# A change to a kernel

A Trainium2 kernel in raw Bass. Each change is traced through the code before it is run; then its result is given, and at the end why.

## The inputs

From the reference program:

~~~python
D_MODEL = 1024
BATCH = 1
SEQ = 256
DEPTH = 1
CHUNK = 64
Q_BLOCK = 128
ATT_HEADS = 8
ATT_HEAD_DIM = 64
ATT_WIDTH = ATT_HEADS * ATT_HEAD_DIM
IDX_HEADS = 8
IDX_DIM = 64
TOPK_MAX = 256
REL_BUCKETS = 32
REL_MAX_DIST = 1024
CONV_CH = 512
CONV_WIDTH = 31
N_BRANCH = 2
PEER_HEADS = 8
N_KEYS = 128
N_EXPERTS = N_KEYS * N_KEYS
PEER_QDIM = 256
PEER_HALF = PEER_QDIM // 2
PEER_TOPK = 16
PEER_TOKEN_BLOCK = 128
PLE_DIM = 256
EPS = 1e-6
IN_WIDTHS = (ATT_WIDTH, ATT_WIDTH, ATT_WIDTH, IDX_HEADS * IDX_DIM, IDX_DIM, IDX_HEADS, 2 * CONV_CH, N_BRANCH * D_MODEL)
IN_TOTAL = 3 * ATT_WIDTH + IDX_HEADS * IDX_DIM + IDX_DIM + IDX_HEADS + 2 * CONV_CH + N_BRANCH * D_MODEL
CTX_LEN = 256
GRID_W = 64
D_MIX = D_MODEL
D_CONV = D_MIX // 2
D_RWKV = D_MIX - D_CONV
RWKV_HEAD = 64
RWKV_HEADS = D_RWKV // RWKV_HEAD
W_LORA = 64
A_LORA = 64
G_LORA = 128
N_DIR = 2
D_FF = ((8 * D_MODEL // 3 + 127) // 128) * 128
PROJ = 3 * D_CONV + 3 * D_RWKV + W_LORA + A_LORA + G_LORA
def setup_inputs(seed=0):
    out = dict(first_inputs(seed))
    for name, value in second_inputs(seed + 1).items():
        if name != "x":
            out[name + "_2"] = value
    return out
def setup_inputs(seed=0):
    import zlib
    import numpy as np
    out = dict(_drawn_inputs(seed))
    spreads = {}
    factors = {'rel_bias': 3.026,
     'b_gate': 5.868,
     'q_norm_g': 3.935,
     'k_norm_g': 4.287,
     'conv_ln_b': 3.869,
     'ple_norm_g': 6.212,
     'ctx_2': 8.0,
     'c_ctx_2': 8.0,
     'ada_b_2': 4.541,
     'rw_w0_2': 3.631,
     'rw_w_up_2': 8.0,
     'rw_a0_2': 2.868,
     'rw_k_k_2': 24.172,
     'rw_k_a_2': 8.0,
     'rw_ln_g_2': 5.931,
     'rw_ln_b_2': 64.0,
     'ffn_conv_b_2': 40.77,
     'norm2_g_2': 3.113}
    for name, (base, spread) in spreads.items():
        noise = np.random.default_rng([zlib.crc32(name.encode()), seed]).standard_normal(out[name].shape)
        drawn = base * np.exp(spread * noise) if base else spread * noise
        out[name] = __import__('jax').numpy.asarray(drawn.astype(out[name].dtype))
    for name, factor in factors.items():
        out[name] = (out[name] * factor).astype(out[name].dtype)
    return out
~~~

## The kernel

This version passes the check below. Parts that the changes do not touch are left out, as marked.

~~~python
from contextlib import ExitStack
import math
import numpy as np
import concourse.bass as bass
from concourse import mybir
F32 = mybir.dt.float32
U32 = mybir.dt.uint32
ALU = mybir.AluOpType
ACT = mybir.ActivationFunctionType
AX_X = mybir.AxisListType.X
P = 128
T = 256
TB = T // P
D = 1024
DC = D // P
# ... lines 16 to 23 left out
PH, NK, PK = 8, 128, 16
NSEL = PH * PK
QUARTERS = 4
HEADS = PH // QUARTERS
# ... lines 28 to 41 left out
RING = 8
GROUP = 2
# ... lines 44 to 131 left out
    tile("ctx_k", part(w, 0, DC, K20, 512))
# ... lines 133 to 150 left out
def build(nc, dram, out_dram):
# ... lines 152 to 154 left out
    tile_at = {name: i for i, (name, _, _) in enumerate(tiles)}
    with ExitStack() as ctx:
        sems = {}
        def S(name):
            if name not in sems:
                sems[name] = ctx.enter_context(nc.semaphore(name))
            return sems[name]
        def whole(handle, shape):
            return handle[tuple(slice(0, n) for n in shape)]
        def sb(name, shape, dt=F32):
            return whole(ctx.enter_context(nc.sbuf_tensor(name, shape, dt)), shape)
# ... lines 166 to 181 left out
        actT = sb("actT", [P, DC, T])
        normed = sb("normed", [P, TB, D])
        stat = sb("stat", [P, 80])
# ... lines 185 to 189 left out
        def K(name, p=P):
            at, n = KC[name]
            return const[0:p, at:at + n]
# ... lines 193 to 195 left out
        PS = whole(ctx.enter_context(nc.psum_tensor("psum", [P, 8, 512], F32)), [P, 8, 512])
        G = [PS[:, 2 * i:2 * i + 2, :].rearrange("p i n -> p (i n)") for i in range(2)]
        AUX = PS[:, 4:8, :]
# ... lines 199 to 247 left out
        dots, gelu, acts = [r.take(RING).rearrange("p (g n) -> p g n", n=GROUP) for _ in range(3)]
# ... lines 249 to 258 left out
        qpT = chunks(16)
# ... lines 260 to 262 left out
        keysT = r.take(2 * PH * NK).rearrange("p (g n) -> p g n", g=2 * PH)
        gbc = r.take(D)
        r = rest
        sc = [r.take(2 * PH * NK).rearrange("p (g n) -> p g n", g=2 * PH) for _ in range(TB)]
# ... lines 267 to 279 left out
        spread_e, spread_g = [r.take(HEADS * PK * QUADS) for _ in range(2)]
# ... lines 281 to 286 left out
        def scan_memory(full, r, free, beside=None):
# ... lines 288 to 345 left out
        ctx_m.tiles, ctx_m.wide, ctx_m.roots = ("ctx_k", "ctx_lora", "ctx_v"), G, G[0]
# ... lines 347 to 374 left out
        for i, (_, _, parts) in enumerate(tiles):
            n_parts[i % WSLOTS] += len(parts)
            landed_at.append(16 * n_parts[i % WSLOTS])
        def sp_weights(sp):
            for i, (name, width, parts) in enumerate(tiles):
# ... lines 380 to 390 left out
                if i >= WSLOTS:
                    sp.wait_ge(S("tile_done"), i - WSLOTS + 1)
# ... lines 393 to 397 left out
        def pe_tile(pe, name, buffer=True):
            i = tile_at[name]
            _, width, parts = tiles[i]
            pe.wait_ge(S(f"landed{i % WSLOTS}"), landed_at[i])
            if buffer and i >= 2:
                pe.wait_ge(S(f"freed{i % 2}"), i // 2)
            kc = parts[0][1]
            return ring[:, i % WSLOTS, 0:kc * width].rearrange("p (k n) -> p k n", n=width), G[i % 2]
        def pe_features(pe, name, act, n_chunks=4):
            w, out = pe_tile(pe, name)
            kc = w.shape[1]
            for c in range(n_chunks):
                for k in range(kc):
                    mm = nc.tensor.matmul(out[:, c * T:(c + 1) * T], w[:, k, c * P:(c + 1) * P], act[:, k, :],
                                          start=(k == 0), stop=(k == kc - 1))
            mm.then_inc(S("tile_done"), 1)
        def pe_tokens(pe, name, act):
# ... lines 415 to 420 left out
            mm.then_inc(S("tile_done"), 1)
        def product(eng, name, chunks=4):
            i = tile_at[name]
            eng.wait_ge(S("tile_done"), i + 1)
            return G[i % 2]
        def freed(name):
            return S(f"freed{tile_at[name] % 2}")
        def feat(ps, n=4):
            return ps[:, 0:n * T].rearrange("p (c t) -> p c t", c=n)
# ... lines 430 to 441 left out
        def act_norm(act, tag, src, dst, col, ready=(), gain=False):
            blocks = TB if tag == "n6" else 1
            for b in range(blocks):
                for name, v in ready:
                    act.wait_ge(S(name), v if blocks == 1 else b + 1)
                nc.scalar.activation(dst[:, b, :], src[:, b, :], ACT.Square,
                                     accum_out=stat[:, col + b:col + b + 1]).then_inc(S("norm_squares"), 1)
            act.wait_ge(S("norm_squares"), so_far(tag, TB, TB))
            nc.scalar.activation(stat[:, col + 2:col + 4], stat[:, col:col + 2], ACT.Sqrt, scale=1.0 / D,
                                 bias=K("eps")).then_inc(S("norm_root"), 1)
            if not gain:
                act.wait_ge(S("norm_recip"), so_far(tag, 1, 1))
                nc.scalar.activation(dst[:, 0, :], src[:, 0, :], ACT.Copy,
                                     scale=stat[:, col + 4:col + 5]).then_inc(S("normed_ok"), 1)
        def dve_norm(dve, steps, tag, src, dst, col, gain=None, ready=()):
            if tag != "n6":
                for name, v in ready:
                    dve.wait_ge(S(name), v)
                nc.vector.tensor_tensor_reduce(dst[:, 1, :], src[:, 1, :], src[:, 1, :], 1.0, 0.0, ALU.mult, ALU.add,
                                               stat[:, col + 1:col + 2]).then_inc(S("norm_squares"), 1)
            dve.wait_ge(S("norm_root"), so_far(tag, 1, 1))
            nc.vector.reciprocal(stat[:, col + 4:col + 6], stat[:, col + 2:col + 4]).then_inc(S("norm_recip"), 1)
# ... lines 464 to 509 left out
        def pe_project(pe):
            pe.wait_ge(S("const_in"), 16)
            pe.wait_ge(S("rel_in"), 32)
            nc.tensor.matmul(AUX[0:AH, 0, 0:3 * P], relb, onehot, start=True, stop=True).then_inc(S("rel_pe"), 1)
# ... lines 514 to 529 left out
            mm.then_inc(S("tile_done"), 1)
# ... lines 531 to 604 left out
        def act_first(act):
# ... lines 606 to 609 left out
            nc.scalar.copy(hbias, AUX[0:AH, 0, 0:3 * P]).then_inc(S("rel_cp"), 1)
# ... lines 611 to 614 left out
            nc.scalar.activation(sg, feat(product(act, "glu_g")), ACT.Sigmoid).then_inc(freed("glu_g"), 1)
            for g, name in enumerate(("q", "k")):
                nc.scalar.copy(qk[:, 2 * g:2 * g + 2, :], toks(product(act, name))).then_inc(freed(name), 1)
            act.wait_ge(freed("k"), tile_at["k"] // 2 + 1)
            act.wait_ge(freed("q"), tile_at["q"] // 2 + 1)
            nc.scalar.activation(qksq, qk, ACT.Square).then_inc(S("qk_sq"), 1)
            nc.scalar.copy(vtok, toks(product(act, "v"))).then_inc(freed("v"), 1)
            act.wait_ge(S("toep_pe"), 1)
            nc.scalar.copy(toep, AUX[:, :, :].rearrange("p i (h t) -> p (i h) t", h=2)).then_inc(S("toep_cp"), 1)
            act.wait_ge(S("qk_ss"), 1)
            nc.scalar.activation(qks, qks, ACT.Sqrt, scale=1.0 / HD, bias=K("eps")).then_inc(S("qk_rt"), 1)
            nc.scalar.copy(qiT, feat(product(act, "qi"))).then_inc(freed("qi"), 1)
            out = product(act, "kiwi")
            nc.scalar.copy(kiT, out[:, 0:T])
            nc.scalar.copy(wi, out[:, 512:512 + TB * AH].rearrange("p (b n) -> p b n", b=TB)).then_inc(freed("kiwi"), 1)
            act.wait_ge(freed("kiwi"), tile_at["kiwi"] // 2 + 1)
            act.wait_ge(freed("qi"), tile_at["qi"] // 2 + 1)
# ... lines 632 to 641 left out
            def gates_of(i):
# ... lines 643 to 646 left out
                ins.then_inc(freed(f"gate{i}"), 1)
# ... lines 648 to 650 left out
            nc.scalar.activation(lnr, AUX[:, 1, 0:T], ACT.Sqrt, bias=K("eps")).then_inc(S("cv_rt"), 1)
            nc.scalar.copy(silu_0, silu_c[:, 0, :]).then_inc(S("silu_c"), 1)
# ... lines 653 to 656 left out
            for b in range(TB):
# ... lines 658 to 663 left out
                nc.scalar.copy(prT[:, 0:m, :], AUX[:, 0:m // 4, :].rearrange("p i (h t) -> p (i h) t", t=P)).then_inc(
                    S("pt_cp"), 1)
                act.wait_ge(S("av_pe"), b + 1)
                nc.scalar.copy(attT[:, :, b * P:(b + 1) * P],
                               AUX[:, 0, :].rearrange("p (c t) -> p c t", c=4)).then_inc(S("av_cp"), 1)
        def dve_first(dve, st):
# ... lines 670 to 680 left out
            dve.wait_ge(freed("glu_g"), tile_at["glu_g"] // 2 + 1)
            nc.vector.tensor_tensor(upad[:, :, TAPS - 1:], ps, sg, ALU.mult).then_inc(freed("glu_a"), 1)
            dve.wait_ge(freed("glu_a"), tile_at["glu_a"] // 2 + 1)
# ... lines 684 to 704 left out
            nc.vector.tensor_scalar(kT, AUX[:, 2:4, :].rearrange("p i (c t) -> p (i c) t", t=T), C("k_g"), None,
                                    ALU.mult).then_inc(S("kT_cp"), 1)
            for b in range(TB):
# ... lines 708 to 720 left out
                hide = K("hide").rearrange("p (b t) -> p b t", b=TB)[:, b, 0:n]
# ... lines 722 to 731 left out
            st.link(nc.vector.tensor_tensor(ycv, ycv, AUX[:, 0:1, 0:T].to_broadcast([P, CC, T]), ALU.subtract))
# ... lines 733 to 759 left out
            for i in range(2):
                if i:
                    some(3)
                dve.wait_ge(freed("gate2"), tile_at["gate2"] // 2 + 1)
                dve.wait_ge(freed("gate3"), tile_at["gate3"] // 2 + 1)
                nc.vector.tensor_tensor(mixT[:, 4 * i:4 * i + 4, :], feat(product(dve, f"conv_out{i}")),
                                        gates[:, DC + 4 * i:DC + 4 * i + 4, :], ALU.mult).then_inc(
                                            freed(f"conv_out{i}"), 1)
            for i in range(2):
                some(3)
                nc.vector.tensor_tensor(ysq, feat(product(dve, f"att_out{i}")), gates[:, 4 * i:4 * i + 4, :],
                                        ALU.mult).then_inc(freed(f"att_out{i}"), 1)
                dve.wait_ge(freed(f"att_out{i}"), tile_at[f"att_out{i}"] // 2 + 1)
# ... lines 773 to 779 left out
        def add_product(dve, name, tag):
            for i in range(2):
                dst = xres[:, :, 512 * i:512 * (i + 1)]
                nc.vector.tensor_tensor(dst, toks(product(dve, f"{name}{i}")), dst, ALU.add).then_inc(
                    freed(f"{name}{i}"), 1)
        def wait_freed(eng, name):
            eng.wait_ge(freed(name), tile_at[name] // 2 + 1)
# ... lines 787 to 791 left out
        def pool_first(pool):
# ... lines 793 to 799 left out
            pool.dma_start(keysT, dram["keysT"]).then_inc(S("keys_in"), 16)
# ... lines 801 to 826 left out
        normed_rows = nc.dram_tensor("normed_rows", (T, D), F32, kind="Internal").ap()
        scratch = nc.dram_tensor("bias_rows", (AH, 3 * P), F32, kind="Internal").ap()
        PER_TURN = RING // GROUP
        TURNS = NSEL // RING
        GROUPS = PER_TURN * TURNS
        SUMS = AUX[:, 0:2, :]
        SUM_READS = 3
        assert TURNS * RING == NSEL and RING % QUADS == 0 and GROUP * 2 == QUADS
        def rows_ahead(b, t, g):
            return t * RING + (NSEL * b + g * GROUP)
        def turn_slots(b, t, first=0, count=RING):
            for k in range(first, first + count):
                n = NSEL * b + k
                yield k, n % RING, t * RING + n, t + n // RING + 1
# ... lines 841 to 852 stand in the diff
            n = HEADS * PK
            for j in range(QUADS):
                mm = nc.tensor.matmul(dst[QP * j:QP * (j + 1), :], K("ident_q"), src[:, n * j:n * (j + 1)],
                                      start=True, stop=True)
            mm.then_inc(S(f"spread_{what}"), 1)
        def pe_select(pe, b, quarter):
            for _ in range(SELECT_PIECES - 1):
                yield
            for what in "eg":
                pe_spread(pe, what, QUARTERS * b + quarter, SPREAD[what])
            yield
        def quad_row(b, g):
            if b == 0:
                return (normed, high)[g // 2][:, g % 2, :]
# ... lines 867 to 870 left out
        def pe_quads(pe):
            pe.wait_ge(S("last_tokens"), 16)
            pe.wait_ge(S("ckk_dve"), 3)
            for g in range(QUADS):
                if g >= 2:
                    pe.wait_ge(S("quads_cp"), g - 1)
                for i in range(2):
                    for j in range(QUADS):
                        mm = nc.tensor.matmul(G[g % 2][QP * j:QP * (j + 1), 512 * i:512 * (i + 1)],
                                              K("ident")[:, QP * g:QP * (g + 1)], quad_last[:, 512 * i:512 * (i + 1)],
                                              start=True, stop=True)
                        if i == 1:
                            mm.then_inc(S("quads_pe"), 1)
                yield
        def act_quads(act):
            product(act, "ctx_v")
            for g in range(QUADS):
                act.wait_ge(S("quads_pe"), QUADS * (QUADS if g == QUADS - 1 else g + 1))
                nc.scalar.copy(quad_row(1, g), G[g % 2]).then_inc(S("quads_cp"), 1)
                yield
        def act_quad_tokens(act, half):
            for j in range(QUADS):
                src = normed_rows[0:P].rearrange("(g t) d -> t g d", g=QUADS)
                act.dma_start((normed, high)[half][QP * j:QP * (j + 1), :, :], src[:, 2 * half:2 * half + 2, :]).then_inc(
                    S(f"quad_in{half}"), 16)
        def pe_queries(pe):
# ... lines 897 to 946 stand in the diff
            act.wait_ge(S("gate_sub"), QUARTERS * b + quarter + 1)
            nc.scalar.activation(tsc, tsc, ACT.Exp).then_inc(S("gate_exp"), 1)
            yield
        def dve_queries(dve, st, mod):
            wait_freed(dve, "mix_out0")
            wait_freed(dve, "mix_out1")
            dve.sem_inc(S("dve_mixed"), 1)
            dve.wait_ge(S("gbc_in"), 16)
            dve_norm(dve, st, "n2", xres, normed, 8, gain=gbc)
            copy_turned_plain(dve, "n2")
            for _ in mod:
                pass
            dve.wait_ge(S("ada_used"), 6 * DC)
            st.settle()
# ... lines 961 to 971 left out
        def copy_turned_plain(dve, tag):
            for i in (1, 3):
                dve.wait_ge(S("turn_pe"), so_far(tag, DC // 2, i + 1))
                nc.vector.tensor_copy(actT[:, 2 * i:2 * i + 2, :],
                                      aux[i].rearrange("p (c t) -> p c t", c=2)).then_inc(S("turn_dve"), 1)
        def dve_select(dve, st, b, quarter):
            heads = range(quarter * PH // QUARTERS, (quarter + 1) * PH // QUARTERS)
            n_h = len(heads)
            n_s = 2 * n_h
            scores = sc[b][:, 2 * heads[0]:2 * heads[-1] + 2, :]
            turn = QUARTERS * b + quarter
            dve.wait_ge(S("sc_cp"), TB * quarter + b + 1)
# ... lines 984 to 1004 left out
            for a in range(PK // 2):
                n = PK // (a + 1)
# ... lines 1007 to 1012 left out
            n = PK // 2
            st.run(nc.vector.tensor_tensor(cs[:, :, at:at + n], v[:, :, 0, n:PK],
                                           v[:, :, 1, 0:1].to_broadcast([P, n_h, n]), ALU.add))
            st.run(nc.vector.scalar_tensor_tensor(ci[:, :, at:at + n], ix[:, :, 0, n:PK], float(NK),
# ... lines 1017 to 1036 left out
            nc.vector.tensor_tensor(tsc, tsc, bc(gsum, P, n_h, PK), ALU.subtract).then_inc(S("gate_sub"), 1)
            for h in range(n_h):
                if h:
                    yield
                st.link(nc.vector.tensor_tensor(eq, K("iota").unsqueeze(1).to_broadcast([P, PK, NCAND]),
                                                bc(tposf[:, h, :], P, PK, NCAND), ALU.is_equal))
                st.link(nc.vector.tensor_tensor(eq, eq, ci[:, h:h + 1, :].to_broadcast([P, PK, NCAND]), ALU.mult))
                st.link(nc.vector.tensor_reduce(eif[:, h * PK:(h + 1) * PK], eq, AX_X, ALU.add))
            es = slice(heads[0] * PK, (heads[-1] + 1) * PK)
            n = n_h * PK
            quad = K("quad").unsqueeze(1).to_broadcast([P, n, QUADS])
            nc.vector.tensor_tensor(spread_e.rearrange("p (n g) -> p n g", g=QUADS), bc(eif, P, n, QUADS), quad,
                                    ALU.mult).then_inc(S("spread_e_in"), 1)
            if turn == 0:
                dve.wait_ge(S("spread_e"), 1)
                nc.vector.tensor_copy(eidx[:, b, es], FIRST["e"]).then_inc(S("eidx_ok"), 1)
            yield
            dve.wait_ge(S("gate_exp"), turn + 1)
            st.link(nc.vector.tensor_reduce(gsum, tsc, AX_X, ALU.add))
            st.link(nc.vector.reciprocal(gsum, gsum))
            st.link(nc.vector.tensor_tensor(tsc, tsc, bc(gsum, P, n_h, PK), ALU.mult))
# ... lines 1058 to 1062 left out
            if turn:
                dve.wait_ge(S("spread_e"), turn + 1)
                nc.vector.tensor_copy(eidx[:, b, es], SPREAD["e"]).then_inc(S("eidx_ok"), 1)
            dve.wait_ge(S("spread_g"), turn + 1)
            nc.vector.tensor_copy(gate[:, b, es], (SPREAD if turn else FIRST)["g"]).then_inc(S("gates_done"), 1)
            dve.wait_ge(S("gates_done"), turn + 1)
            yield
        def pool_rows(pool):
            for n in range(TB * NSEL):
                b, i = divmod(n, NSEL)
                if i % (NSEL // QUARTERS) == 0:
                    pool.wait_ge(S("eidx_ok"), QUARTERS * b + i // (NSEL // QUARTERS) + 1)
# ... lines 1075 to 1095 left out
        def act_group(act, b, t, g, count):
            act.wait_ge(S("dots_ok"), t * PER_TURN + (GROUPS * b + g + 1))
            nc.scalar.activation(gelu[:, g, 0:count], dots[:, g, 0:count], ACT.Gelu_apprx_tanh).then_inc(S("gelu_ok"), 1)
            if isinstance(t, int):
                act.wait_ge(S("gates_done"), QUARTERS * b + (t * RING + g * GROUP + count - 1) // (NSEL // QUARTERS) + 1)
            act.wait_ge(S("gelu_ok"), t * PER_TURN + (GROUPS * b + g + 1))
            for j in range(count):
                nc.scalar.activation(acts[:, g, j:j + 1], gelu[:, g, j:j + 1], ACT.Copy,
                                     scale=gate[:, b, bass.ds(t * RING + (g * GROUP + j), 1)]).then_inc(S("acts_ok"), 1)
            for k, pos, n, filled in turn_slots(b, t, g * GROUP, count):
                j = k - g * GROUP
                act.wait_ge(S("acts_ok"), rows_ahead(b, t, g) + j + 1)
                nc.scalar.activation(diag[:, pos, :], K("ident_q"), ACT.Copy,
# ... lines 1109 to 1122 left out
        def groups_of_rows(eng, group, b, first, last):
            while first < last:
                t, g = divmod(first, PER_TURN)
                if g or t == 0 or last - first < 2 * PER_TURN:
                    group(eng, b, t, g, GROUP)
                    first += 1
                else:
                    end = min(last // PER_TURN, TURNS - 1)
                    if group is act_group:
                        eng.wait_ge(S("gates_done"), TB * QUARTERS)
                    with eng.Fori(t, end) as i:
                        for g in range(PER_TURN):
                            group(eng, b, i, g, GROUP)
                    first = PER_TURN * end
        def pe_rows(pe, b, first, last):
            if first == 0:
# ... lines 1139 to 1145 stand in the diff
            half = P // 2
            for dst, src, i in ((slice(0, P), slice(0, P), 0), (slice(0, half), slice(half, P), 1), (slice(half, P), slice(0, half), 1)):
                x = xres[dst, b, 512 * i:512 * (i + 1)]
                nc.vector.tensor_tensor(x, x, SUMS[src, i, :], ALU.add).then_inc(S("sums_read"), 1)
        def act_ple(act):
            act_norm(act, "n3", xres, normed, 16, ready=[("sums_read", SUM_READS * TB)])
            copy_turned(act, "n3", aux, lambda c: C("ple_g", c), None, actT, 0)
            for i in range(2):
                nc.scalar.activation(sgate[:, :, 512 * i:512 * (i + 1)], toks(product(act, f"ple_gate{i}")),
                                     ACT.Sigmoid).then_inc(freed(f"ple_gate{i}"), 1)
        def dve_ple(dve, st):
            dve_norm(dve, st, "n3", xres, normed, 16, ready=[("sums_read", SUM_READS * TB)])
            copy_turned(dve, "n3", aux, lambda c: C("ple_g", c), None, actT, 1)
            for i in range(2):
# ... lines 1160 to 1164 left out
        def pe_ple(pe):
# ... lines 1166 to 1168 left out
            for i in range(2):
                pe_tokens(pe, f"ple_gate{i}", actT)
# ... lines 1171 to 1173 left out
        def act_ple_proj(act):
            for i in range(2):
                nc.scalar.copy(pproj[:, :, 512 * i:512 * (i + 1)], toks(product(act, f"ple_proj{i}"))).then_inc(
                    freed(f"ple_proj{i}"), 1)
                yield
            for g in range(2):
                act.wait_ge(S("gatebc_pe"), g + 1)
                nc.scalar.copy(gatebc[:, g, :], gate_bank(g)).then_inc(S("gatebc_ok"), 1)
                yield
        def pe_ple_proj(pe):
# ... lines 1184 to 1189 left out
            for g, first in enumerate((2 * DC, 5 * DC)):
                wait_freed(pe, f"ple_proj{g}")
                for c in range(DC):
                    mm = nc.tensor.matmul(gate_bank(g)[:, c * P:(c + 1) * P],
                                          modT[:, first + c, 0:1].to_broadcast([P, P]), K("ident"), start=True, stop=True)
                mm.then_inc(S("gatebc_pe"), 1)
                yield
        def gate_bank(g):
            return G[tile_at[f"ple_proj{g}"] % 2]
        NORMS = dict(x1=(0, 0, 0, "norm1_g"), ctx=(1, 0, 1, "norm1_g"), x2=(2, 3 * DC, 0, "norm2_g"))
        def sp_ctx(sp):
            wait_freed(sp, "mix_out1")
            act_load(sp, "lora", loraup, dram["lora_up"].rearrange("d p n -> p d n"))
            sp.wait_ge(S("sc_pe"), QUARTERS * TB)
# ... lines 1204 to 1208 left out
        def modulated(norm):
            g, first, n, _ = NORMS[norm]
# ... lines 1211 to 1224 left out
        class Solve:
            def __init__(self, eng, full):
                self.eng, self.t = eng, "x" if full else "c"
                self.events = dict(pe=pe_events(full), dve=dve_events(full), act=act_events(full))
            def sem(self, who):
                return S(f"{self.t}_{who}_solve")
# ... lines 1231 to 1234 left out
        def banks_of(full):
            return [PS[:, i:i + 2, :] for i in ((0, 2, 4, 6) if full else (0, 2, 6))]
# ... lines 1237 to 1243 left out
        def woven(pieces, steps, at):
            for k, _ in enumerate(pieces):
                if k in at:
                    next(steps)
        def pe_scan_common(pe, m, t):
# ... lines 1249 to 1253 left out
            for j in range(TB):
                for c in range(RC):
                    mm = nc.tensor.transpose(m.wide[1][:, j * 512 + c * P:j * 512 + (c + 1) * P],
                                             m.v[:, c, j * P:(j + 1) * P], K("ident"))
# ... lines 1258 to 1264 left out
        def head_rows(dst, src):
            for b in range(TB):
                for c in range(RC):
                    at = 2 * (RC * b + c)
                    mm = nc.tensor.matmul(dst[:, at:at + 2], src[:, c, b * P:(b + 1) * P], K("head_mean2"), start=True, stop=True)
            return mm
        def heads_over_rows(dst):
            for b in range(TB):
                for c in range(RC):
                    for h in range(2):
                        at = 2 * (RC * b + c) + h
                        mm = nc.tensor.matmul(dst[HD * h:HD * (h + 1), c * T + b * P:c * T + (b + 1) * P],
                                              per_head[:, at:at + 1].to_broadcast([P, HD]), K("ident"), start=True, stop=True)
            return mm
        def act_scan_common(act, m, t):
            yield
            act.wait_ge(S(t + "vt_pe"), 1)
            nc.scalar.copy(m.vtok, toks(m.wide[1])).then_inc(S(t + "vt_cp"), 1)
# ... lines 1283 to 1288 left out
        def dve_scan_common(dve, st, m, t):
# ... lines 1290 to 1305 left out
            nc.vector.tensor_tensor(m.kk, m.kk, feat(m.roots), ALU.mult).then_inc(S(t + "kk_dve"), 1)
# ... lines 1307 to 1345 left out
        def act_direction(act, m, t, d):
# ... lines 1347 to 1374 left out
            for i, dst in ((1, m.atok), (3, m.ktok)):
                act.wait_ge(S(t + "tok_pe"), 3 * d + i)
                nc.scalar.copy(dst, toks(m.wide[0])).then_inc(S(t + "tok_a"), 1)
# ... lines 1378 to 1515 left out
        def act_pair(act, m, t, d, j):
# ... lines 1517 to 1524 left out
            nc.scalar.copy(m.sX[:, :, :, 0:HD], m.atok[:, j, :].rearrange("p (q g n) -> p g q n", q=RC, g=2)).then_inc(
# ... lines 1526 to 1528 left out
            nc.scalar.copy(m.sX[:, :, :, HD:P], heads_of(bk[2], 256)).then_inc(sv_.sem("act"), 1)
            for n in range(SOLVE_LEVELS - 1):
                if n == 1:
                    sv_.wait("dve", pair, "V0")
                if n < SOLVE_LEVELS - 2:
                    sv_.wait("pe", pair, f"ST{n}")
                    nc.scalar.copy(m.sAT[:, (n + 1) % 2], heads_of(bk[0], 0)).then_inc(sv_.sem("act"), 1)
                sv_.wait("pe", pair, f"S{n}")
                nc.scalar.copy(m.sA[:, (n + 1) % 2], heads_of(bk[1], 0)).then_inc(sv_.sem("act"), 1)
# ... lines 1538 to 1540 left out
            nc.scalar.copy(m.sX[:, 1], four_of(bk[1][:, 1, :])).then_inc(sv_.sem("act"), 1)
            yield
            sv_.wait("dve", pair, "M")
            nc.scalar.copy(by_chunks(m.N, d, j), heads_of(PS[:, 0:2, :], 256)).then_inc(sv_.sem("act"), 1)
            yield
        def dve_pair(dve, st, m, t, d, j):
# ... lines 1547 to 1574 left out
            nc.vector.tensor_tensor(dst, dst, heads_of(PS[:, 0:2, :], 0), ALU.add).then_inc(sv_.sem("dve"), 1)
# ... lines 1576 to 1634 left out
        def pe_ctx_in(pe):
            pe.wait_ge(S("eidx_ok"), SPREAD_BEFORE)
            pe.wait_ge(S("gates_done"), SPREAD_BEFORE)
# ... lines 1638 to 1654 left out
            for name, n_chunks in (("ctx_k", 4), ("ctx_v", 4), ("ctx_lora", 1)):
                w, out = pe_tile(pe, name)
                for c in range(n_chunks):
                    for k in range(DC):
                        mm = nc.tensor.matmul(out[:, c * T:(c + 1) * T], w[:, k, c * P:(c + 1) * P], actT[:, k, :],
                                              start=(k == 0), stop=(k == DC - 1))
                        if c == n_chunks - 1 and k == DC - 1:
                            mm.then_inc(S("tile_done"), 1)
# ... lines 1663 to 1665 left out
        def act_ctx_in(act):
            act.wait_ge(S("mod_ok"), 1)
            act.wait_ge(S("tile_done"), tile_at["peer_q3"] + 1)
# ... lines 1669 to 1675 left out
            nc.scalar.copy(ctx_m.k, feat(product(act, "ctx_k"))).then_inc(freed("ctx_k"), 1)
            for _ in range(5):
                yield
            nc.scalar.copy(ctx_m.v, feat(product(act, "ctx_v"))).then_inc(freed("ctx_v"), 1)
# ... lines 1680 to 1682 left out
        def act_lora(act, m, t, name):
# ... lines 1684 to 1687 left out
            nc.scalar.copy(m.lora[64:P, 0, :], ps[64:P, 0:T]).then_inc(freed(name), 1)
        def dve_ctx_in(dve, st):
            dve.wait_ge(S("tile_done"), tile_at["peer_q3"] + 1)
# ... lines 1691 to 1722 left out
        def act_x_in(act):
# ... lines 1724 to 1726 left out
            def take(name, dst):
                nc.scalar.copy(dst, feat(product(act, name))).then_inc(freed(name), 1)
# ... lines 1729 to 1742 left out
        def dve_x_in(dve, st):
# ... lines 1744 to 1756 left out
            nc.vector.tensor_tensor(u, u, ps, ALU.mult).then_inc(freed("x_cx"), 1)
# ... lines 1758 to 1773 left out
        def pe_y(pe):
# ... lines 1775 to 1804 left out
            out_steps(pairs[TB * RC:]).then_inc(S("tile_done"), 1)
# ... lines 1806 to 1841 left out
        def act_y(act):
            act.wait_ge(S("gn_var"), 1)
            nc.scalar.activation(per_head, GV[:, 0:16], ACT.Sqrt, bias=K("gn_eps")).then_inc(S("gn_rt"), 1)
# ... lines 1845 to 1868 left out
        def add_gated(dve, st, name, gate_, temps):
            dve.wait_ge(S("gatebc_ok"), 2)
            for i in range(2):
                tmp = temps[i].rearrange("p c t -> p (c t)").rearrange("p (b n) -> p b n", b=TB)
                cols = slice(512 * i, 512 * (i + 1))
                nc.vector.tensor_tensor(tmp, toks(product(dve, f"{name}{i}")),
                                        gatebc[:, gate_:gate_ + 1, cols].to_broadcast([P, TB, 512]),
                                        ALU.mult).then_inc(freed(f"{name}{i}"), 1)
                wait_freed(dve, f"{name}{i}")
                nc.vector.tensor_tensor(xres[:, :, cols], xres[:, :, cols], tmp, ALU.add).then_inc(S(name + "_ok"), 1)
        def pe_ff(pe):
            pe_turn(pe, "n5", normed, aux, ready=[("rw_out_ok", 2)])
            turned(pe, "n5")
            for i in range(FC // 2):
                pe_features(pe, f"up{i}", actT)
            n_tiles = (FC + 3) // 4
            for i in range(n_tiles):
                w, _ = pe_tile(pe, f"down{i}", buffer=False)
# ... lines 1887 to 1890 left out
                for k, b in whole_tile:
# ... lines 1892 to 1895 left out
                    if f == FC - 1 or i < n_tiles - 1 and (k, b) == whole_tile[-1]:
                        mm.then_inc(S("tile_done"), 1)
        def act_ff(act):
            act_norm(act, "n5", xres, normed, 40, ready=[("rw_out_ok", 2)])
            gain, shift = modulated("x2")
            copy_turned(act, "n5", aux, gain, shift, actT, 0)
            act.wait_ge(S("img_zero"), 1)
            act_load(act, "fg", fgbc, dram["final_g"].partition_broadcast(P))
            for i in range(FC // 2):
                ps = product(act, f"up{i}")
# ... lines 1906 to 1908 left out
                for c in range(2):
                    nc.scalar.copy(img[:, at + c, 1:GR + 1, 1:GW + 1],
# ... lines 1911 to 1915 left out
        def dve_ff(dve, st):
# ... lines 1917 to 1920 left out
            copy_turned(dve, "n5", aux, gain, shift, actT, 1)
            for i in range(FC // 2):
# ... lines 1923 to 1939 left out
                ps = product(dve, f"up{i}")
# ... lines 1941 to 1943 left out
                ins.then_inc(freed(f"up{i}"), 1)
                wait_freed(dve, f"up{i}")
                dve.sem_inc(S("ff_ok"), 2)
        def dve_end(dve, st):
            last = f"down{(FC + 3) // 4 - 1}"
            for b in range(TB):
                dve.wait_ge(S("tile_done"), tile_at[last] + 1 + b)
                st.link(nc.vector.tensor_tensor(normed[:, b, :], AUX[:, 2 * b:2 * b + 2, :].rearrange("p i n -> p (i n)"),
# ... lines 1952 to 1963 left out
        def stage(pe=None, act=None, dve=None, pieces=1):
            order.append(("stage", dict(pe=pe, act=act, dve=dve), pieces))
        def scan_stages(m, t):
            def one(pe, act, dve, pieces, *a, joined=(), rest=0):
                return dict(pe=lambda e: pe(e, m, t, *a), act=act and (lambda e: act(e, m, t, *a)),
                            dve=lambda e, st: dve(e, st, m, t, *a), pieces=pieces, joined=joined, rest=rest)
            def in_turns(steps, counts):
                for n in counts:
                    for _ in range(n):
                        next(steps, None)
                    yield
            def direction(d):
                return dict(pe=lambda e: in_turns(pe_direction(e, m, t, d), (1, 0, 0, 0, 0, 0, 1, 0, 2)),
                            act=lambda e: in_turns(act_direction(e, m, t, d), (1, 1, 1, 2, 2, 0, 3, 0, 1)),
                            dve=lambda e, st: in_turns(dve_direction(e, st, m, t, d), (1, 1, 2, 1 + d, 2, 2, 2, 1, 1)),
                            pieces=9)
# ... lines 1980 to 1985 left out
        SPREAD_BEFORE = 2
        def select_stage(b, quarter):
            return dict(pe=lambda pe: pe_select(pe, b, quarter), act=lambda act: act_select(act, b, quarter), dve=lambda dve, st: dve_select(dve, st, b, quarter),
                        pieces=SELECT_PIECES)
# ... lines 1990 to 1994 left out
        beside = [select_stage(b, q) for b in range(TB) for q in range(QUARTERS) if b or q]
        n_first = len(beside)
        pieces = [[] for _ in range(SELECT_EVERY * (n_first - 1) + SELECT_PIECES)]
        for i, f in enumerate(beside):
            for k in range(f["pieces"]):
                pieces[SELECT_EVERY * i + k].append((i, k))
        early = [dict(act=act_ctx_norm, dve=dve_ctx_norm, pieces=1),
                 dict(pe=pe_ctx_in, act=act_ctx_in, dve=dve_ctx_in, pieces=17)]
        scan = list(scan_stages(ctx_m, "c"))
        early.append(scan.pop(0))
        early.append(dict(pe=pe_quads, act=act_quads, pieces=QUADS))
        turn = SELECT_EVERY * (SPREAD_BEFORE - 2) + SELECT_PIECES
        for f in early:
            for k in range(f["pieces"]):
                pieces[turn].append((len(beside), k))
# ... lines 2010 to 2015 stand in the diff
        for i, f in enumerate(beside[n_first:], n_first):
            for k in range(f["pieces"]):
                if k in f.get("joined", ()):
                    pieces[-1].append((i, k))
                else:
                    pieces.append([(i, k)])
            pieces += [[]] * f.get("rest", 0)
        n_groups = TB * GROUPS
        pieces[GROUPS + 4].append((len(beside), 0))
        beside.append(dict(act=act_ple_load, pieces=1))
        assert len(pieces) < n_groups, len(pieces)
        order.append(("beside", beside, pieces))
        stage(pe=pe_ple, act=act_ple, dve=dve_ple)
        stage(pe=pe_x_in, act=act_x_in, dve=dve_x_in)
# ... lines 2030 to 2042 left out
        def run_order(engine, call, rows_of, rows_end):
            for kind, *what in order:
                if kind == "stage":
                    functions, _ = what
                    if functions[engine] is not None:
                        for _ in call(functions[engine]) or ():
                            pass
                    continue
                beside, pieces = what
                going = [call(f[engine]) if f.get(engine) is not None and f["pieces"] > 1 else f.get(engine)
                         for f in beside]
                lag = 0 if engine == "pe" else 1
                turn, ended = 0, None
                while turn < n_groups:
                    b, first = divmod(turn, GROUPS)
                    at = turn - lag
                    if len(pieces) + lag <= turn < (b + 1) * GROUPS:
# ... lines 2060 to 2066 left out
                    if last == GROUPS:
                        if b + 1 == TB:
                            rows_end(b)
                        else:
                            assert last == first + 1
                            ended = b
                    for i, k in pieces[at] if 0 <= at < len(pieces) else ():
                        if beside[i]["pieces"] > 1:
                            if going[i] is not None:
                                next(going[i], None)
                        elif going[i] is not None:
                            for _ in call(going[i]) or ():
                                pass
                    turn += last - first
        block = ctx.enter_context(nc.Block())
        @block.sync
        def _(sp):
# ... lines 2084 to 2087 left out
        def _(pe):
            run_order("pe", lambda f: f(pe), lambda b, i, j: pe_rows(pe, b, i, j), lambda b: None)
        @block.scalar
        def _(act):
            run_order("act", lambda f: f(act), lambda b, i, j: groups_of_rows(act, act_group, b, i, j), lambda b: None)
        @block.vector
        def _(dve):
# ... lines 2095 to 2098 left out
        def _(pool):
            pool_first(pool)
            pool_rows(pool)
def kernel(**inputs):
# ... lines 2103 to 2132 left out
    arrays = {
# ... lines 2134 to 2138 left out
        "keysT": np.ascontiguousarray(a["peer_sub_keys"][0].reshape(2 * PH, NK, P).transpose(2, 0, 1)),
# ... lines 2140 to 2158 left out
~~~

## The check

Each version is built for the chip and then run in the instruction-level simulator with its race detector on. The run must end, and the outputs must be finite and agree with the reference within bounds. A version can fail by a data race, a semaphore race, a deadlock, NaN or inf, wrong values, a read of memory that it has not written, or a refusal by the build. The simulator fills memory that was never written with NaN and refuses most reads of bytes that still belong to an earlier tile.

## Change 1, to the kernel above

~~~diff
--- before.py
+++ after.py
@@ -841,12 +841,14 @@
         SELECT_PIECES = 10
         SELECT_EVERY = 8
         def score_bank(quarter, b):
-            return 2 * (quarter % 2) + b
+            return 2 + b
         SPREAD = {what: AUX[:, 2 + i, 0:HEADS * PK] for i, what in enumerate("eg")}
         FIRST = {"e": AUX[:, 0, 0:HEADS * PK], "g": PS[:, 2 * (tile_at["ctx_k"] % 2), 0:HEADS * PK]}
         assert tile_at["ctx_k"] == tile_at["peer_q2"] + 2
         def pe_spread(pe, what, turn, dst):
             pe.wait_ge(S(f"spread_{what}_in"), turn + 1)
+            if turn:
+                pe.wait_ge(S("sc_cp"), QUARTERS * TB)
             if turn:
                 pe.wait_ge(S("eidx_ok" if what == "e" else "gates_done"), turn)
             src = spread_e if what == "e" else spread_g
@@ -897,50 +899,72 @@
             pe_turn(pe, "n2", normed, aux)
             turned(pe, "n2")
             pe.wait_ge(S("keys_in"), 16)
-            for i in range(QUARTERS + 1):
-                if i == QUARTERS - 1:
-                    pe_spread(pe, "e", 0, FIRST["e"])
-                if i < QUARTERS:
-                    pe_features(pe, f"peer_q{i}", actT)
+            for i in range(QUARTERS - 2):
+                pe_features(pe, f"peer_q{i}", actT)
+                pe_scores(pe, i)
+            for c in pe_features_by_chunk(pe, f"peer_q{QUARTERS - 2}", actT):
+                if c in (1, 2):
+                    pe_spread(pe, "eg"[c - 1], 0, FIRST["eg"[c - 1]])
+        def pe_scores(pe, i):
+            wait_freed(pe, f"peer_q{i}")
+            for b in range(TB):
                 if i:
-                    wait_freed(pe, f"peer_q{i - 1}")
-                    if i == QUARTERS - 1:
-                        pe_spread(pe, "g", 0, FIRST["g"])
-                        pe.wait_ge(S("eidx_ok"), 1)
-                    for b in range(TB):
-                        if i > 2:
-                            pe.wait_ge(S("sc_cp"), TB * (i - 3) + b + 1)
-                        for g in range(4 * i - 4, 4 * i):
-                            mm = nc.tensor.matmul(AUX[:, score_bank(i - 1, b), (g % 4) * P:(g % 4 + 1) * P],
-                                                  qpT[:, g, b * P:(b + 1) * P], keysT[:, g, :], start=True, stop=True)
-                        mm.then_inc(S("sc_pe"), 1)
+                    pe.wait_ge(S("sc_cp"), TB * (i - 1) + b + 1)
+                for g in range(4 * i, 4 * i + 4):
+                    mm = nc.tensor.matmul(AUX[:, score_bank(i, b), (g % 4) * P:(g % 4 + 1) * P],
+                                          qpT[:, g, b * P:(b + 1) * P], keysT[:, g, :], start=True, stop=True)
+                mm.then_inc(S("sc_pe"), 1)
+        def pe_features_by_chunk(pe, name, act):
+            w, out = pe_tile(pe, name)
+            for c in range(4):
+                for k in range(DC):
+                    mm = nc.tensor.matmul(out[:, c * T:(c + 1) * T], w[:, k, c * P:(c + 1) * P], act[:, k, :],
+                                          start=(k == 0), stop=(k == DC - 1))
+                if c == 3:
+                    mm.then_inc(S("tile_done"), 1)
+                yield c
+        def pe_late_queries(pe):
+            pe_scores(pe, QUARTERS - 2)
+            for _ in pe_features_by_chunk(pe, f"peer_q{QUARTERS - 1}", actT):
+                yield
+            pe_scores(pe, QUARTERS - 1)
+            yield
         def act_queries(act):
             wait_freed(act, "mix_out0")
             act_norm(act, "n2", xres, normed, 8, ready=[("dve_mixed", 1)], gain=True)
             copy_turned(act, "n2", aux, None, None, actT, 0)
             act.wait_ge(S("normed_ok"), so_far("n2", TB, TB))
             act.dma_start(normed_rows.rearrange("(b p) d -> p b d", p=P), normed).then_inc(S("normed_out"), 16)
-            for i in range(QUARTERS + 1):
-                if i < QUARTERS:
-                    nc.scalar.copy(qpT[:, 4 * i:4 * i + 4, :], feat(product(act, f"peer_q{i}"))).then_inc(
-                        freed(f"peer_q{i}"), 1)
-                if i == 1:
+            for i in range(QUARTERS - 2):
+                act_query(act, i)
+                if i == 0:
                     act.wait_ge(S("ada_used"), 6 * DC)
-                if i:
-                    for b in range(TB):
-                        act.wait_ge(S("sc_pe"), TB * (i - 1) + b + 1)
-                        nc.scalar.copy(sc[b][:, 4 * i - 4:4 * i, :],
-                                       AUX[:, score_bank(i - 1, b), :].rearrange("p (g n) -> p g n", n=P)).then_inc(
-                            S("sc_cp"), 1)
-                if i == 1:
+                act_scores(act, i)
+                if i == 0:
                     act.wait_ge(S("normed_out"), 16)
                     act.wait_ge(S("turn_pe"), so_far("n2", DC // 2, DC // 2))
                     for half in range(2):
                         act_quad_tokens(act, half)
-                if i == 2:
-                    for _ in act_select(act, 0, 0):
-                        pass
-                    nc.scalar.activation(gelu[:, 0, 0:1], K("eps"), ACT.Gelu_apprx_tanh)
+            for _ in act_select(act, 0, 0):
+                pass
+            nc.scalar.activation(gelu[:, 0, 0:1], K("eps"), ACT.Gelu_apprx_tanh)
+            act_query(act, QUARTERS - 2)
+        def act_query(act, i):
+            nc.scalar.copy(qpT[:, 4 * i:4 * i + 4, :], feat(product(act, f"peer_q{i}"))).then_inc(freed(f"peer_q{i}"), 1)
+        def act_scores(act, i):
+            for b in range(TB):
+                act.wait_ge(S("sc_pe"), TB * i + b + 1)
+                nc.scalar.copy(sc[b][:, 4 * i:4 * i + 4, :],
+                               AUX[:, score_bank(i, b), :].rearrange("p (g n) -> p g n", n=P)).then_inc(S("sc_cp"), 1)
+        def act_late_queries(act):
+            act_scores(act, QUARTERS - 2)
+            yield
+            for _ in range(2):
+                yield
+            act_query(act, QUARTERS - 1)
+            yield
+            act_scores(act, QUARTERS - 1)
+            yield
         def act_select(act, b, quarter):
             for _ in range(5):
                 yield
@@ -1139,7 +1163,7 @@
                 if b:
                     pe.wait_ge(S("sums_read"), SUM_READS * b)
                 else:
-                    pe.wait_ge(S("sc_cp"), 4 * TB)
+                    pe.wait_ge(S("eidx_ok"), 1)
             groups_of_rows(pe, pe_group, b, first, last)
         def dve_rows_out(dve, b):
             dve.wait_ge(S("row_used"), NSEL * (b + 1))
@@ -2010,6 +2034,9 @@
                 turn += 1
             beside.append(f)
         assert turn <= len(pieces)
+        for k in range(QUARTERS + 1):
+            pieces[k].append((len(beside), k))
+        beside.append(dict(pe=pe_late_queries, act=act_late_queries, pieces=QUARTERS + 1))
         n_first = len(beside)
         beside += scan
         beside += [dict(pe=pe_ple_proj, act=act_ple_proj, pieces=4)]
~~~

### Trace

1. The diff, hunk by hunk.
   - `score_bank` becomes `2 + b`, so scores use AUX banks 2 and 3 (PSUM banks 6, 7) in every quarter.
   - `pe_spread` gains a wait on `sc_cp` >= 8 for turns after 0.
   - `pe_queries` runs only peer_q0 to peer_q2. It places the turn-0 spreads between the chunks of peer_q2.
   - `pe_scores`, `pe_features_by_chunk` and `pe_late_queries` are new and cover scores 2, peer_q3 and scores 3.
   - `act_queries` is cut to match. `act_query`, `act_scores` and `act_late_queries` are new.
   - `pe_rows` waits for `eidx_ok` >= 1 where it waited for `sc_cp` >= 8.
   - A five-piece stage with the late queries is put on pieces 0 to 4.

2. Score banks. Is the reuse of banks 2 and 3 ordered? For i = 0 no `sc_cp` count is waited on, but `turned(pe, "n2")` precedes. For i = 1 the wait is `sc_cp` >= 1 for b = 0 and >= 2 for b = 1; for i = 3 it is 5 and 6. `act_scores` increments once per (i, b) in that same order, so each count means that the former content of that bank has been copied. Every score write follows its reader.

3. SPREAD lies in AUX banks 2 and 3, now used by the scores of every quarter. Turn 1 and later wait for `sc_cp` >= QUARTERS * TB = 8, the last score copy. No score is written after that, so the two uses do not meet. The existing waits on `eidx_ok` and `gates_done` order spread against spread.

4. Row sums. `SUMS = AUX[:, 0:2, :]` are PSUM banks 4 and 5. Scores no longer touch them. Another user is FIRST["e"] in AUX bank 0, which DVE copies before `eidx_ok` reaches 1. `pe.wait_ge(S("eidx_ok"), 1)` therefore protects that copy from the first row matmul.

5. Deadlock in the first part. DVE select turn 0 needs `sc_cp` >= 1, which `act_scores(act, 0)` gives. `act_select(act, 0, 0)` gives the exponent after `gate_sub`, before ACT needs peer_q2. PE does q0, scores 0, q1, scores 1, then q2 with spread e after chunk 1 and spread g after chunk 2. DVE raises `spread_e_in`, waits for `spread_e` >= 1, then goes on to the gates and `spread_g`. ACT waits for tile peer_q2 only after its select part. No cycle appears in the printed lines.

6. Deadlock in the late part. PE piece 0 waits for `freed` of peer_q2, which ACT signals at the end of `act_queries`. PE chunks 0 to 3 fall on pieces 0 to 3, scores 3 on piece 4. ACT's generator gives scores 2 on piece 0, nothing on 1 and 2, the query copy on 3 and scores 3 on 4, one turn behind PE. At turn 4 PE needs ACT's row group 4 and the copy of peer_q3; ACT does both in its turn 4. Spread turn 1 is at piece 9, by which time `sc_cp` can be 8. DVE at quarter 2, from piece 8, needs `sc_cp` >= 5. This closes.

7. The spread targets inside peer_q2. The lines are `FIRST = {"e": AUX[:, 0, 0:HEADS * PK], "g": PS[:, 2 * (tile_at["ctx_k"] % 2), 0:HEADS * PK]}` and `assert tile_at["ctx_k"] == tile_at["peer_q2"] + 2`. HEADS * PK = 2 * 16 = 32 columns. The two tile numbers have one parity, and `pe_tile` returns `G[i % 2]` with `G[i]` = PS banks 2i and 2i+1 flattened. So FIRST["g"] is columns 0 to 31 of the very region where peer_q2 is being built. Is that region dead when the spread is issued?

8. Running the loop. Chunk c writes `out[:, c * T:(c + 1) * T]`: c = 0 columns 0-255, c = 1 columns 256-511 (first bank), c = 2 and 3 columns 512-1023 (second bank). After c = 1, spread e goes to AUX bank 0, which is harmless. After c = 2, `pe_spread(pe, "g", 0, FIRST["g"])` does four matmuls with `start=True, stop=True` into partitions QP*j of columns 0-31. These overwrite the finished chunk 0 on all 128 partitions. The PSUM page of the Trainium skill states that a matmul with the first flag overwrites its output elements.

9. Could ACT have read chunk 0 beforehand? `act_query(act, 2)` copies `feat(product(act, "peer_q2"))`, all 1024 columns, after `tile_done`, which is incremented only at `if c == 3`. Spread g comes earlier on the same PE queue. The TensorE page of the Trainium skill says that matmuls start and complete in program order, so the copy always finds the gates in those columns. The removed form issued spread g only after `wait_freed(pe, f"peer_q{i - 1}")` with i = 3, that is after peer_q2 had been copied out; the new form has lost that wait.

10. What follows. `feat` maps columns 0-31 to chunk 0, tokens 0-31, so `qpT[:, 8, 0:32]` holds spread gate values in place of query features. `pe_scores(pe, 2)` for b = 0 uses g = 8, the first half of head 4. For those 32 tokens the scores are wrong but finite, so other keys are selected and the gates and expert rows of head 4 change. Nothing later recomputes them.

11. Is it seen first as a race? Writes of chunk 0 and spread g are both on PE. ACT's read follows `tile_done`, which is later than both. DVE's copy of FIRST["g"] follows `spread_g`; the next writer of that region is ctx_k, behind `pe.wait_ge(S("gates_done"), SPREAD_BEFORE)`. PE's chunk 3 writes the other bank of the pair while DVE reads. What remains is DVE's read of that first bank beside ACT's read of peer_q2, which nothing printed orders. The PSUM page says read against read in one bank also collides on the chip. Whether the detector reports two reads is not shown, so this is only a possible failure. The overwrite is certain.

12. Aliasing of `qpT` and `keysT`, which now live into the row turns, rests on left-out allocation lines and is not decided here. The forecast is wrong values: spread g destroys 32 columns of peer_q2 on every schedule before ACT copies them. The unordered reads of one bank rank second.

Verdict before the run: it gives wrong values (chance of passing: 6 in 100).

### Result

The version failed with a data race.

~~~text
PsumBankConflict: PSUM bank conflict (core 0): Activation READ(psum) and the earlier DVE READ(psum) both use PSUM bank 2, partitions 0-31, and nothing orders them: the earlier instruction is DVE instruction #422 and engine Activation is only synchronized with DVE instructions through #421.
Prior Instruction I-9113 : DVE TensorCopy wait:S[spread_g]>=1 out=[dt.float32@arena_set+256:[[35488, 128], [1, 32]]] in=[dt.float32@psum_set+1024:[[4096, 128], [1, 32]]]  update:S[gates_done]++1
Current Instruction I-6600 : ACT TensorCopy wait:S[tile_done]>=20 out=[dt.float32@arena_set+22808:[[35488, 128], [1, 1024]]] in=[dt.float32@psum_set+1024:[[4096, 128], [1, 1024]]]  update:S[freed1]++1
~~~

## Trying a fix

Step 11 found this pair: DVE #422 copies `FIRST["g"]` from bank 2 while ACT's I-6600, after `tile_done` >= 20, copies peer_q2 there. Steps 7 to 9 give the root, the shared target. The spread needs peer_q1's freed pair, and peer_q3 must await `gates_done` >= 1.

~~~diff
--- before.py
+++ after.py
@@ -844,6 +844,6 @@
             return 2 + b
         SPREAD = {what: AUX[:, 2 + i, 0:HEADS * PK] for i, what in enumerate("eg")}
-        FIRST = {"e": AUX[:, 0, 0:HEADS * PK], "g": PS[:, 2 * (tile_at["ctx_k"] % 2), 0:HEADS * PK]}
-        assert tile_at["ctx_k"] == tile_at["peer_q2"] + 2
+        FIRST = {"e": AUX[:, 0, 0:HEADS * PK], "g": PS[:, 2 * (tile_at["peer_q3"] % 2), 0:HEADS * PK]}
+        assert tile_at["peer_q3"] == tile_at["peer_q1"] + 2 == tile_at["peer_q2"] + 1
         def pe_spread(pe, what, turn, dst):
             pe.wait_ge(S(f"spread_{what}_in"), turn + 1)
@@ -926,4 +926,5 @@
         def pe_late_queries(pe):
             pe_scores(pe, QUARTERS - 2)
+            pe.wait_ge(S("gates_done"), 1)
             for _ in pe_features_by_chunk(pe, f"peer_q{QUARTERS - 1}", actT):
                 yield
~~~

Bank 0 is free when spread g is issued, because `pe_scores(pe, 1)` has waited for peer_q1's copy. The new wait puts peer_q3's writes, and through `tile_done` ACT's read, behind DVE's copy. DVE raises that count without needing any late query, so no cycle appears. peer_q2 is no longer overwritten. The main risk is in left-out allocations: `qpT` or `keysT` may share bytes with buffers of the row turns. Chance of passing: 68 in 100.

The patched version failed with a data race.

~~~text
RaceCondition: Single-core race (core 0)
WRITE(arena) without proper synchronization with prior op WRITE(arena) which is Activation instruction #73, but this WRITE is only synchronized with Activation instructions through #72.
Prior Instruction I-6599 : ACT Activation out=[dt.float32@arena_set+520:[[35488, 128], [1, 1]]] in=[dt.float32@const_set+128:[[2586, 128], [1, 1]], 0, 1, 0] func=ActivationFunctionType.Gelu_apprx_tanh 
Current Instruction I-6603 : ACT Activation wait:S[dots_ok]>=1 out=[dt.float32@arena_set+520:[[35488, 128], [1, 2]]] in=[dt.float32@arena_set+512:[[35488, 128], [1, 2]], 0, 1, 0] func=ActivationFunctionType.Gelu_apprx_tanh  update:S[gelu_ok]++1
~~~

### A second try, on top of the first

The first try's fault is gone: no bank conflict is reported, and ACT has passed the copy of peer_q2. A fault it hid now shows. I-6599 is the warm-up `nc.scalar.activation(gelu[:, 0, 0:1], K("eps"), ACT.Gelu_apprx_tanh)`, ACT #73, which raises no semaphore. I-6603 is the gelu of the first `act_group`; it writes two columns from the same address, arena+520, after `dots_ok` >= 1, which proves ACT only through #72. The old loop went on to ACT's waits for the last scores, which PE wrote after ACT's later copies. The change moved these waits into `act_late_queries`, whose piece 0 comes after ACT's first row group. ACT must therefore wait for its own later increment. The copy in `act_query(act, QUARTERS - 2)` follows the warm-up and supplies one.

~~~diff
--- before.py
+++ after.py
@@ -951,4 +951,5 @@
             nc.scalar.activation(gelu[:, 0, 0:1], K("eps"), ACT.Gelu_apprx_tanh)
             act_query(act, QUARTERS - 2)
+            wait_freed(act, f"peer_q{QUARTERS - 2}")
         def act_query(act, i):
             nc.scalar.copy(qpT[:, 4 * i:4 * i + 4, :], feat(product(act, f"peer_q{i}"))).then_inc(freed(f"peer_q{i}"), 1)
~~~

The wait is for the increment of the copy just issued, so it cannot deadlock, and it covers the warm-up before it, as the wait on kiwi's count covers the unsignalled copy into `kiT`. The count is the one PE already uses, and the next increment of that semaphore comes after the wait. The first row group has barely run, so later clashes of row buffers with `qpT` or `keysT`, set by left-out lines, remain the risk. Chance of passing: 66 in 100.

The patched version passed the check.

The run confirms both orders under the race detector, with outputs in bounds; the patched version was not run on a chip. It cures both faults and keeps the change. The second try added ACT's wait alone, so that wait is what removed the reported race; it holds ACT's queue until the copy ends. PE's new wait was not tested apart from the new target, and it likely repeats order that the first row matmul already has; the lines that would show this are left out. "ACT must therefore wait" is too strong: a warm-up target that no other instruction uses would also do.

## Why change 1 failed

`tile_done` carries PE's knowledge to ACT, and PE knew DVE only up to its `spread_g_in` increment. DVE's copy of g comes after that, and ACT waited for nothing that the copy raises. Before the change, `wait_freed` on peer_q2 stood ahead of spread g and guarded both the reads and the data.

The second rule: for this detector, ACT's two writes to the same SBUF bytes needed a semaphore chain or an explicit drain between them. Queue order alone did not count there, although PE's write of spread g over its own chunk 0 in PSUM drew no report. Whether the warm-up pair could go wrong on a chip is not shown. The warm-up's order came from ACT's later waits on `sc_pe`, through PE's wait for ACT's copies.

The PSUM page of the Trainium skill counts a ScalarE read with a VectorE read on one bank and quadrant as a collision, with error 1004 and mostly wrong data. A chip would be harmed when the two reads overlap, and by the overwrite on any timing.

The trace in hindsight. Step 11 found the exact pair, "DVE's read of that first bank beside ACT's read of peer_q2, which nothing printed orders", and then set it aside as "only a possible failure" because it was unsure that two reads are reported. The PSUM page, which it cites, includes reads against reads, and the first result shows that the detector reports them. A missing order does not depend on timing, so it was as certain as the overwrite, and it stopped the run before outputs could be compared. Step 12's ranking was therefore wrong.

Steps 7 to 10, which decide the overwrite, hold against the code, though the resulting wrong values were not run to the end.

No step looked at the unsignalled warm-up into `gelu`. Step 5 followed ACT past it for deadlock only, and step 6 placed the late scores in the row turns without asking which earlier writes their waits had covered. The aliasing that step 12 left open brought no failure in the last run.

To carry over. When a change moves a PSUM write ahead of the `wait_freed` that used to precede it, check whether it overwrites data that is still to be read, check every pair of engines on that bank and quadrant, two reads included, and count an unordered pair as a failure that the race detector reports before any wrong value is compared. When it moves a wait later, ask which unsignalled writes of the same engine that wait had covered.
